# A change to a kernel

A Trainium2 kernel in Tile for eight cores. Each change is traced through the code before it is run; then its result is given, and at the end why.

## The inputs

From the reference program:

~~~python
D_MODEL = 2048
BATCH = 1
SEQ = 512
DEPTH = 1
MIX_WIDTH = D_MODEL
FOURIER_HEAD_DIM = 128
FOURIER_HEADS = (MIX_WIDTH // 2) // FOURIER_HEAD_DIM
FOURIER_WIDTH = FOURIER_HEADS * FOURIER_HEAD_DIM
GMLP_HEAD_DIM = 128
GMLP_HEADS = (MIX_WIDTH - FOURIER_WIDTH) // GMLP_HEAD_DIM
GMLP_WIDTH = GMLP_HEADS * GMLP_HEAD_DIM
CHUNK = 128
IN_WIDTH = FOURIER_WIDTH + 2 * GMLP_WIDTH
D_FF = (-(-8 * D_MODEL // (3 * 256))) * 256
EPS = 1e-6
kernel_name = "hybrid_fnet_gmlp_encoder_block"
_drawn_inputs = setup_float32
def setup_float32(seed: int = 0) -> dict:
    key = jax.random.key(0)
    ks = jax.random.split(key, 16)
    f32 = jnp.float32
    L = DEPTH
    x = jax.random.normal(ks[0], (BATCH, SEQ, D_MODEL), f32)
    norm_mix = 1.0 + 0.02 * jax.random.normal(ks[1], (L, D_MODEL), f32)
    w_in = jax.random.normal(ks[2], (L, D_MODEL, IN_WIDTH), f32) * D_MODEL ** -0.5
    w_fourier = jax.random.normal(ks[3], (L, FOURIER_HEADS, FOURIER_HEAD_DIM, FOURIER_HEAD_DIM), f32) * FOURIER_HEAD_DIM ** -0.5
    sgu_norm = 1.0 + 0.02 * jax.random.normal(ks[4], (L, GMLP_WIDTH), f32)
    w_spatial = jax.random.normal(ks[5], (L, GMLP_HEADS, CHUNK, CHUNK), f32) * CHUNK ** -0.5
    b_spatial = 1.0 + 0.02 * jax.random.normal(ks[6], (L, GMLP_HEADS, CHUNK), f32)
    w_out = jax.random.normal(ks[7], (L, MIX_WIDTH, D_MODEL), f32) * MIX_WIDTH ** -0.5
    norm_ffn = 1.0 + 0.02 * jax.random.normal(ks[8], (L, D_MODEL), f32)
    w_gate = jax.random.normal(ks[9], (L, D_MODEL, D_FF), f32) * D_MODEL ** -0.5
    w_up = jax.random.normal(ks[10], (L, D_MODEL, D_FF), f32) * D_MODEL ** -0.5
    w_down = jax.random.normal(ks[11], (L, D_FF, D_MODEL), f32) * D_FF ** -0.5
    norm_final = 1.0 + 0.02 * jax.random.normal(ks[12], (D_MODEL,), f32)
    return {"x": x, "norm_mix": norm_mix, "w_in": w_in, "w_fourier": w_fourier,
            "sgu_norm": sgu_norm, "w_spatial": w_spatial, "b_spatial": b_spatial,
            "w_out": w_out, "norm_ffn": norm_ffn, "w_gate": w_gate, "w_up": w_up,
            "w_down": w_down, "norm_final": norm_final}
def setup_float32(seed=0):
    import zlib
    import numpy as np
    out = dict(_drawn_inputs(seed))
    spreads = {}
    factors = {'norm_mix': 3.354,
     'sgu_norm': 24.09,
     'b_spatial': 22.946,
     'norm_ffn': 13.978,
     'norm_final': 8.474}
    for name, (base, spread) in spreads.items():
        noise = np.random.default_rng([zlib.crc32(name.encode()), seed]).standard_normal(out[name].shape)
        drawn = base * np.exp(spread * noise) if base else spread * noise
        out[name] = __import__('jax').numpy.asarray(drawn.astype(out[name].dtype))
    for name, factor in factors.items():
        out[name] = (out[name] * factor).astype(out[name].dtype)
    return out
def setup_inputs():
    return {k: jnp.asarray(v).astype(jnp.bfloat16) for k, v in setup_float32(0).items()}
~~~

## The kernel

This version passes the check below.

~~~python
import numpy as np
import ml_dtypes
import concourse.bass as bass
from concourse import mybir
from concourse.replica_groups import get_hbm_peer
BF = mybir.dt.bfloat16
F32 = mybir.dt.float32
I32 = mybir.dt.int32
AF = mybir.ActivationFunctionType
ALU = mybir.AluOpType
ET = mybir.EngineType
ALL = ("core_a", "core_b", "hbm")
COLS = ("hbm", "core_a", "core_b")
GROUPS = [list(range(8))]
D = 2048
EPS = 1e-6
HS = 257
def input_shard_spec():
    return {
        "x": (None, None, "hbm"),
        "w_in": (None, "hbm", None),
        "norm_mix": (None, "hbm"),
        "w_fourier": (None, ALL, None, None),
        "sgu_norm": (None, ALL),
        "w_spatial": (None, ALL, None, None),
        "b_spatial": (None, ALL, None),
        "w_out": (None, None, COLS),
        "w_gate": (None, None, ALL),
        "w_up": (None, None, ALL),
        "w_down": (None, None, COLS),
        "norm_ffn": (None, COLS),
        "norm_final": (COLS,),
    }
def kernel(tc, ins, outs):
    nc = tc.nc
    out = outs[0]
    x = ins["x"]
    w_in = ins["w_in"]
    kk = [np.concatenate([[256], np.arange(0, 256, 4)]), np.arange(2, 256, 4), np.concatenate([np.arange(1, 256, 4), np.arange(3, 256, 4)])]
    sign = np.where(kk[2] % 4 == 1, -1.0, 1.0)[None, :]
    co, si = ([f(2.0 * np.pi * ((np.arange(128)[:, None] * k[None, :]) % 512) / 512.0) for k in kk] for f in (np.cos, np.sin))
    cs_np = np.concatenate([co[0], si[0], co[1], si[1], co[2], sign * si[2], si[2], -sign * co[2]], axis=1)
    d = np.arange(128)
    ang = 2.0 * np.pi * ((d[:, None] * d[None, :]) % 128) / 128.0
    dft_np = np.concatenate([np.cos(ang), np.sin(ang), cs_np], axis=1).astype(ml_dtypes.bfloat16)
    dft_d = nc.inline_tensor(dft_np, name="dft")
    NDFT = dft_np.shape[1]
    with (
        tc.tile_pool(name="const", bufs=1) as cp,
        tc.tile_pool(name="dram", bufs=1, space=bass.MemoryType.DRAM) as dp,
        tc.tile_pool(name="ps", bufs=1, space=bass.MemoryType.PSUM) as pp,
    ):
        dft = cp.tile([128, NDFT], BF, name="dft")
        ch = dft[:, 0:256]
        ident_t = cp.tile([128, 128], BF, name="ident_t")
        ident = ident_t[:]
        gains = cp.tile([8, 128], BF, name="gains")
        gffn = cp.tile([128, 2], BF, name="gffn")
        gF = cp.tile([128, 2], F32, name="gF")
        gT = cp.tile([128, 8], F32, name="gT")
        wf = cp.tile([128, 128], BF, name="wf")
        wsp = cp.tile([128, 128], BF, name="wsp")
        wspT = cp.tile([128, 128], BF, name="wspT")
        chwf = cp.tile([128, 384], BF, name="chwf")
        b_bc = cp.tile([128, 128], BF, name="b_bc")
        g_sgu_b = cp.tile([128, 1], BF, name="g_sgu_b")
        g_sgu = cp.tile([128, 1], F32, name="g_sgu")
        gfin = cp.tile([128, 256], BF, name="gfin")
        ones = cp.tile([128, 128], BF, name="ones")
        warm = cp.tile([128, 512], BF, name="warm")
        wj = cp.tile([128, 4], F32, name="wj")
        nhalf = cp.tile([128, 4], F32, name="nhalf")
        epst = cp.tile([128, 1], F32, name="epst")
        wgu = cp.tile([128, 16, 1408], BF, name="wgu")
        wd = cp.tile([128, 5, 8, 256], BF, name="wd")
        wdh = cp.tile([128, 4, 256], BF, name="wdh")
        x2a = [cp.tile([128, 8, 512], BF, name=f"x2a{c}") for c in range(2)]
        x2own = [cp.tile([128, 512], BF, name=f"x2own{c}") for c in range(2)]
        ssx_all = cp.tile([128, 8, 4], F32, name="ssx_all")
        ss2_all = cp.tile([128, 8, 4], F32, name="ss2_all")
        sq2 = [cp.tile([128, 512], BF, name=f"sq2{c}") for c in range(2)]
        ss2own = cp.tile([128, 4], F32, name="ss2own")
        ssv_all = cp.tile([128, 8, 4], F32, name="ssv_all")
        ssv = cp.tile([128, 4], F32, name="ssv")
        rstd_bc = cp.tile([128, 512], F32, name="rstd_bc")
        rstd_v = rstd_bc[:].rearrange("p (q t) -> p t q", t=4)
        row1 = dp.tile([1, 512], F32, name="row1")
        rstd2_bc = cp.tile([128, 512], F32, name="rstd2_bc")
        rstd2_v = rstd2_bc[:].rearrange("p (q t) -> p t q", t=4)
        def bank(i, shape=(128, 512), dtype=F32, name=None):
            return pp.tile(list(shape), dtype, tag=f"b{i}", name=name or f"bank{i}")
        def rsqrt_mean(dst, src, n, tmp, cols):
            nc.vector.tensor_scalar(out=tmp, in0=src, scalar1=1.0 / n, scalar2=EPS, op0=ALU.mult, op1=ALU.add)
            return nc.gpsimd.tensor_tensor(out=dst, in0=tmp, in1=nhalf[:, 0:cols], op=ALU.pow)
        with tc.manual_schedule():
            nc.vector.memset(ones[:], 1.0)
            nc.vector.memset(nhalf[:], -0.5)
            nc.vector.memset(epst[:], EPS)
            nc.gpsimd.affine_select(out=ident, in_=ones[:], pattern=[[-1, 128]], compare_op=ALU.is_equal, fill=0.0, base=0, channel_multiplier=1)
            with tc.tile_pool(name="p1", bufs=1) as p1:
              mixf = p1.tile([128, 8, 512], BF, name="mixf")
              mixg = p1.tile([128, 8, 512], BF, name="mixg")
              other = {z: p1.tile([128, 512], BF, name=f"other_{z}") for z in "va"}
              other_u = [p1.tile([128, 256], BF, name=f"other_u{b}") for b in range(2)]
              with tc.collective(
                    replica_groups=GROUPS,
                    shared_outs=[ssx_all[:], ssv_all[:], mixf[:], mixg[:], x2a[0][:], x2a[1][:]] + [o[:] for o in other.values()] + [o[:] for o in other_u],
                    sems=12,
                    stream="a",
              ) as cc:
                wo = p1.tile([128, 16, 256], BF, name="wo")
                yf = p1.tile([128, 513], BF, name="yf")
                yg = p1.tile([128, 512], BF, name="yg")
                xs = p1.tile([128, 4, 1024], BF, name="xs")
                xo = p1.tile([128, 2, 512], BF, name="xo")
                xoG = p1.tile([128, 2, 512], F32, name="xoG")
                xT = p1.tile([128, 8, 512], BF, name="xT")
                wz = {z: p1.tile([128, 8, 256], BF, name=f"w_{z}") for z in "vua"}
                part = {z: p1.tile([128, 2, 512], BF, name=f"part_{z}") for z in "va"}
                part_u = [p1.tile([128, 2, 256], BF, name=f"part_u{b}") for b in range(2)]
                rad = p1.tile([128, 4, 128], BF, name="rad")
                gev = p1.tile([128, 2, 128], BF, name="gev")
                sqj = [p1.tile([128, 256], BF, name=f"sqj{t}") for t in range(4)]
                ssx = p1.tile([128, 4], F32, name="ssx")
                sst = p1.tile([128, 4], F32, name="sst")
                rstd = p1.tile([128, 4], F32, name="rstd")
                a_sb = p1.tile([128, 4, 128], BF, name="a_sb")
                v_pre = p1.tile([128, 4, 128], F32, name="v_pre")
                v_sb = p1.tile([128, 4, 128], BF, name="v_sb")
                vn = p1.tile([128, 4, 128], BF, name="vn")
                uv_c = p1.tile([128, HS], BF, name="uv_c")
                uv_s = p1.tile([128, HS], BF, name="uv_s")
                ut = [p1.tile([128, 256], F32, name=f"ut{b}") for b in range(2)]
                uT = p1.tile([128, 512], BF, name="uT")
                tmpv = p1.tile([128, 4], F32, name="tmpv")
                rstdv = p1.tile([128, 4], F32, name="rstdv")
                svb = p1.tile([128, 512], BF, name="svb")
                x2g = [p1.tile([128, 512], BF, name=f"x2g{c}") for c in range(2)]
                grp_a = nc.scalar.partition_id() // 2
                for k in (0, 2):
                    nc.scalar.dma_start(out=wz["a"][:, k:k + 2, :], in_=w_in[0].rearrange("(k p) n -> p k n", p=128)[:, k:k + 2, bass.ds(grp_a * 256, 256)])
                nc.scalar.activation(wj[:], nhalf[:], AF.Gelu_apprx_tanh)
                nc.vector.memset(warm[:], 0.0)
                wps = bank(2, name="wps")
                for i in range(5):
                    nc.tensor.matmul(wps[:], lhsT=warm[:, 0:128], rhs=warm[:], start=True, stop=True)
                wiv = w_in[0].rearrange("(k p) n -> p k n", p=128)
                xv = x[0].rearrange("(t p) d -> p t d", p=128)
                wov = ins["w_out"][0].rearrange("(k p) n -> p k n", p=128)
                wgv = ins["w_gate"][0].rearrange("(h g c p) n -> p c g h n", p=128, c=2, h=2)
                wuv = ins["w_up"][0].rearrange("(h g c p) n -> p c g h n", p=128, c=2, h=2)
                wgu_v = wgu[:].rearrange("p (c g h) n -> p c g h n", c=2, h=2)
                def after(dma, gate):
                    tc.add_manual_dep(dma.ins, gate.ins.name, mybir.DependencyInfo(mybir.DependencyClass.Sync, mybir.DependencyReason.DATA), reason="load order")
                def load(out_, in_, gate=None):
                    dma = nc.sync.dma_start(out=out_, in_=in_)
                    if gate is not None:
                        after(dma, gate)
                def load_gu(c, h, cols, src, lo, hi, gate=None):
                    load(wgu_v[:, c, :, h, cols:cols + hi - lo], src[:, c, :, h, lo:hi], gate)
                def load_first(c, h, gate=None):
                    load_gu(c, h, 640, wgv, 0, 64, gate)
                    load_gu(c, h, 0, wgv, 64, 448)
                    load_gu(c, h, 704, wuv, 0, 320)
                def load_rest(c, gate=None, hs=range(2)):
                    for h in hs:
                        load_gu(c, h, 384, wgv, 448, 704, gate)
                        load_gu(c, h, 1024, wuv, 320, 704)
                def load_x(j):
                    nc.sync.dma_start(out=xs[:, :, j * 256:(j + 1) * 256], in_=xv[:, :, j * 256:(j + 1) * 256])
                load_x(0)
                nc.sync.dma_start(out=gains[:], in_=ins["norm_mix"][0, :].rearrange("(k p) -> k p", p=128))
                load_x(1)
                load_x(2)
                grp = nc.sync.partition_id() // 2
                pid_v = nc.vector.partition_id()
                half_v = pid_v % 2
                grp_v = pid_v // 2
                def load_w(z, k0, n, gate=None):
                    load(wz[z][:, k0:k0 + n, :], wiv[:, k0:k0 + n, bass.ds(grp * 256 + {"a": 0, "u": 1024, "v": 2048}[z], 256)], gate)
                load_x(3)
                load_w("a", 4, 4)
                load_w("v", 0, 4)
                load_w("v", 4, 4)
                def send_pair(key, dst, src):
                    sem = cc.sems[key]
                    for arm in tc.SwitchCoreId([ET.Pool], n=128):
                        peer = get_hbm_peer(arm.pa)
                        cc.remote_dma(dst, src(1 - arm.logical % 2), remote_sem=sem, pid=peer.peer_pid,
                                      routing_id=peer.peer_routing_id, dma_engine_mask=peer.peer_dma_mask)
                    cc.wait_inc(sem, 16, acquire=[dst])
                def send(dst, src, sem):
                    return cc.remote_dma_broadcast_einops(dst, src, remote_sem=cc.sems[sem], repeat="R p f -> S p R f")
                def gather(dst, src, sem):
                    cc.wait_inc(cc.sems[sem], send(dst, src, sem), acquire=[dst])
                gps = bank(3, (128, 8), BF, name="gps")
                a_ps = [bank(i, (128, 2, 256), name="a_ps") for i in (0, 1)]
                v_ps = [bank(i, (128, 256), name="v_ps") for i in (2, 3)]
                def transposes(k):
                    tp = bank(4 + k % 4, (128, 512), BF, name="tp")
                    for t in range(4):
                        nc.tensor.transpose(tp[:, t * 128:(t + 1) * 128], xs[:, t, k * 128:(k + 1) * 128], ident)
                    if k % 2:
                        nc.scalar.copy(xT[:, k, :], tp[:])
                    else:
                        nc.vector.tensor_copy(xT[:, k, :], tp[:])
                    if k == 0:
                        nc.tensor.transpose(gps[:], gains[:], ident_t[0:8, 0:8])
                        nc.vector.tensor_copy(gT[:], gps[:])
                def gain(z, ks):
                    for k in ks:
                        nc.vector.tensor_scalar(out=wz[z][:, k, :], in0=wz[z][:, k, :], scalar1=gT[:, k:k + 1], scalar2=None, op0=ALU.mult)
                def mm_a(k):
                    gain("a", [k])
                    for t in range(4):
                        nc.tensor.matmul(a_ps[t // 2][:, t % 2, :], lhsT=xT[:, k, t * 128:(t + 1) * 128], rhs=wz["a"][:, k, :], start=(k == 0 and t % 2 == 0), stop=(k == 7), skip_group_check=True)
                def mm_v(ts):
                    for k in range(8):
                        for t in ts:
                            nc.tensor.matmul(v_ps[t][:], lhsT=xT[:, k, t * 128:(t + 1) * 128], rhs=wz["v"][:, k, :], start=(k == 0), stop=(k == 7))
                def mm_u(b, k):
                    for e in range(2):
                        nc.tensor.matmul(u_ps[b][:, e, :], lhsT=wz["u"][:, k, e * 128:(e + 1) * 128], rhs=xT[:, k, b * 256:(b + 1) * 256], start=(k == 0 and e == 0), stop=(k == 7), skip_group_check=True)
                def evac(z, t, src, on_act):
                    dst = part[z][:].rearrange("p e (t d) -> p e t d", t=4)[:, :, t, :]
                    src = src.rearrange("p (e d) -> p e d", e=2)
                    if on_act:
                        return nc.scalar.activation(dst, src, AF.Copy, scale=rstd[:, t:t + 1])
                    return nc.vector.tensor_scalar(out=dst, in0=src, scalar1=rstd[:, t:t + 1], scalar2=None, op0=ALU.mult)
                def send_part(key, z):
                    send_pair(key, other[z][:], lambda e: part[z][:, e, :])
                def own(dst, z, lo=0, hi=512):
                    nc.vector.tensor_tensor(out=dst, in0=part[z][:, bass.ds(half_v, 1), lo:hi].rearrange("p e n -> p (e n)"), in1=other[z][:, lo:hi], op=ALU.add)
                for step in ("t0", "t1", "t2", "a0", "t3", "a1", "t4", "t5", "a2", "a3", "t6", "t7", "a4", "a5", "a6", "a7"):
                    k = int(step[1])
                    if step == "t5":
                        for t in range(4):
                            if t % 2:
                                gate = nc.scalar.activation(sqj[t][:], xs[:, t, bass.ds(grp_a * 256, 256)], AF.Square, accum_out=ssx[:, t:t + 1])
                            else:
                                own_x = xs[:, t, bass.ds(grp_v * 256, 256)]
                                nc.vector.scalar_tensor_tensor(out=sqj[t][:], in0=own_x, scalar=1.0, in1=own_x, op0=ALU.mult, op1=ALU.mult, accum_out=ssx[:, t:t + 1])
                        gather(ssx_all[:], ssx[:], 4)
                        load(dft[:], dft_d[:, :])
                        load(wf[:], ins["w_fourier"][0, 0], gate)
                        nc.sync.dma_start(out=wsp[:], in_=ins["w_spatial"][0, 0])
                        load_w("u", 0, 4)
                        load_w("u", 4, 4)
                        load(wo[:, 0:4, :], wov[:, 0:4, :])
                    if step[0] == "t":
                        transposes(k)
                    else:
                        mm_a(k)
                gain("v", range(4))
                nc.vector.tensor_reduce(out=sst[:], in_=ssx_all[:].rearrange("p r t -> p t r"), axis=mybir.AxisListType.X, op=ALU.add)
                rsqrt_mean(rstd[:], sst[:], D, sst[:], 4)
                gain("v", range(4, 8))
                nc.vector.tensor_copy(xo[:], xT[:, bass.ds(grp_v * 2, 2), :])
                nc.sync.dma_start(out=row1[0, :].rearrange("(q t) -> q t", t=4), in_=rstd[:])
                for t in (0, 2, 1, 3):
                    gate = evac("a", t, a_ps[t // 2][:, t % 2, :], t < 2)
                send_part(0, "a")
                load(wo[:, 4:8, :], wov[:, 4:8, :], gate)
                load(wo[:, 8:16, :], wov[:, 8:16, :])
                nc.sync.dma_start(out=b_bc[:], in_=ins["b_spatial"][0, 0:1, :].to_broadcast([128, 128]))
                nc.sync.dma_start(out=gffn[:], in_=ins["norm_ffn"][0, :].rearrange("(k p) -> p k", p=128))
                nc.sync.dma_start(out=g_sgu_b[:], in_=ins["sgu_norm"][0, :].rearrange("(p o) -> p o", o=1))
                mm_v((0, 1))
                gain("u", range(8))
                for t in (0, 1):
                    evac("v", t, v_ps[t][:], t == 0)
                cw = bank(6, (128, 256), name="cw")
                nc.tensor.matmul(cw[:, 0:128], lhsT=ch[:, 0:128], rhs=wf[:], start=True, stop=True)
                nc.tensor.matmul(cw[:, 128:256], lhsT=ch[:, 128:256], rhs=wf[:], start=True, stop=True)
                nc.scalar.activation(chwf[:, 0:256], cw[:], AF.Copy, scale=1.0 / 256.0)
                nc.scalar.activation(chwf[:, 256:384], cw[:, 128:256], AF.Copy, scale=-1.0 / 256.0)
                v_ps += [bank(i, (128, 256), name="v_ps") for i in (4, 5)]
                mm_v((2, 3))
                own(a_sb[:].rearrange("p t d -> p (t d)"), "a")
                nc.vector.tensor_tensor(out=rad[:, 0:2, :], in0=a_sb[:, 0:2, :], in1=a_sb[:, 2:4, :], op=ALU.add)
                nc.vector.tensor_tensor(out=rad[:, 2:4, :], in0=a_sb[:, 0:2, :], in1=a_sb[:, 2:4, :], op=ALU.subtract)
                nc.vector.tensor_tensor(out=gev[:, 0, :], in0=rad[:, 0, :], in1=rad[:, 1, :], op=ALU.add)
                nc.vector.tensor_tensor(out=gev[:, 1, :], in0=rad[:, 0, :], in1=rad[:, 1, :], op=ALU.subtract)
                for t in (2, 3):
                    gate = evac("v", t, v_ps[t][:], t == 2)
                send_part(1, "v")
                load(rstd_bc[:], row1[0:1, :].to_broadcast([128, 512]), gate)
                psc = bank(0, (128, HS), name="psc")
                pss = bank(1, (128, HS), name="pss")
                def dft_mm(ps, i):
                    def mm(c0, n, lhsT, col, start, stop):
                        nc.tensor.matmul(ps[:, c0:c0 + n], lhsT=lhsT, rhs=dft[:, 256 + col:256 + col + n], start=start, stop=stop, skip_group_check=True)
                    mm(0, 65, gev[:, 0, :], 65 * i, True, False)
                    mm(65, 64, gev[:, 1, :], 130 + 64 * i, False, False)
                    mm(129, 128, rad[:, 2, :], 258 + 256 * i, False, False)
                    mm(129, 128, rad[:, 3, :], 386 + 256 * i, False, True)
                dft_mm(psc, 0)
                nc.scalar.copy(uv_c[:], psc[:])
                dft_mm(pss, 1)
                nc.vector.tensor_copy(uv_s[:], pss[:])
                u_ps = [bank(7, (128, 2, 256), name="u_ps")] + [bank(i, (128, 1, 256), name="u_ps") for i in (2, 3)]
                for k in range(3):
                    mm_u(0, k)
                psm = bank(6, (128, HS), name="psm")
                psp = bank(4, (128, HS), name="psp")
                nc.tensor.matmul(psm[:], lhsT=chwf[:, 0:128], rhs=uv_c[:], start=True, stop=False)
                nc.tensor.matmul(psp[:], lhsT=chwf[:, 0:128], rhs=uv_c[:], start=True, stop=False)
                nc.tensor.matmul(psm[:], lhsT=chwf[:, 256:384], rhs=uv_s[:], start=False, stop=True)
                nc.tensor.matmul(psp[:], lhsT=chwf[:, 128:256], rhs=uv_s[:], start=False, stop=True)
                by_k = "p (j lo hi) -> p hi lo j"
                of_ps = "p (hi lo j) -> p hi lo j"
                nc.scalar.copy(yf[:, 0:256].rearrange(by_k, lo=2, hi=2), psm[:, 1:257].rearrange(of_ps, lo=2, hi=2))
                nc.scalar.copy(yf[:, 512:256:-1].rearrange(by_k, lo=2, hi=2), psp[:, 1:257].rearrange(of_ps, lo=2, hi=2))
                nc.scalar.copy(yf[:, 256:257], psm[:, 0:1])
                gather(mixf[:, :, 0:256], yf[:, 0:256], 3)
                for b in range(2):
                    own(v_pre[:, 2 * b:2 * b + 2, :].rearrange("p t d -> p (t d)"), "v", 256 * b, 256 * b + 256)
                    nc.scalar.activation(v_sb[:, 2 * b:2 * b + 2, :], v_pre[:, 2 * b:2 * b + 2, :], AF.Gelu_apprx_tanh)
                for t in range(4):
                    gate = nc.vector.scalar_tensor_tensor(out=sqj[t][:, 0:128], in0=v_sb[:, t, :], scalar=1.0, in1=v_sb[:, t, :], op0=ALU.mult, op1=ALU.mult, accum_out=ssv[:, t:t + 1])
                gather(ssv_all[:], ssv[:], 5)
                load_gu(0, 0, 640, wgv, 0, 64, gate)
                mixf_inc = send(mixf[:, :, 256:512], yf[:, 256:512], 6)
                for k in range(3, 8):
                    mm_u(0, k)
                def u_part(b, e):
                    src = u_ps[b + e][:, 0, :] if b else u_ps[0][:, e, :]
                    return nc.vector.tensor_tensor(out=part_u[b][:, e, :].rearrange("p (t q) -> p t q", t=2), in0=src.rearrange("p (t q) -> p t q", t=2),
                                                   in1=rstd_v[:, 2 * b:2 * b + 2, :], op=ALU.mult)
                u_part(0, 0)
                u_part(0, 1)
                nc.vector.tensor_reduce(out=tmpv[:], in_=ssv_all[:].rearrange("p r t -> p t r"), axis=mybir.AxisListType.X, op=ALU.add)
                rsqrt_mean(rstdv[:], tmpv[:], 1024, tmpv[:], 4)
                nc.vector.tensor_copy(g_sgu[:], g_sgu_b[:])
                for e in range(2):
                    for k in range(8):
                        nc.tensor.matmul(u_ps[1 + e][:, 0, :], lhsT=wz["u"][:, k, e * 128:(e + 1) * 128], rhs=xT[:, k, 256:512], start=(k == 0), stop=(k == 7))
                    gate = u_part(1, e)
                for arm in tc.SwitchCoreId([ET.Pool], n=128):
                    peer = get_hbm_peer(arm.pa)
                    for b in range(2):
                        cc.remote_dma(other_u[b][:], part_u[b][:, 1 - arm.logical % 2, :], remote_sem=cc.sems[2 * b], pid=peer.peer_pid,
                                      routing_id=peer.peer_routing_id, dma_engine_mask=peer.peer_dma_mask)
                cc.wait_inc(cc.sems[6], mixf_inc, acquire=[mixf[:, :, 256:512]])
                for b in range(2):
                    cc.wait_inc(cc.sems[2 * b], 16, acquire=[other_u[b][:]])
                load_gu(0, 0, 0, wgv, 64, 448, gate)
                wt = bank(5, (128, 128), BF, name="wt")
                nc.tensor.transpose(wt[:], wsp[:], ident)
                nc.scalar.copy(wspT[:], wt[:])
                nc.scalar.copy(gF[:], gffn[:])
                for t in range(4):
                    if t % 2:
                        nc.scalar.activation(vn[:, t, :], v_sb[:, t, :], AF.Copy, scale=rstdv[:, t:t + 1])
                    else:
                        nc.vector.tensor_scalar(out=vn[:, t, :], in0=v_sb[:, t, :], scalar1=rstdv[:, t:t + 1], scalar2=None, op0=ALU.mult)
                ops = {(0, 0): 0, (0, 1): 4, (1, 0): 1, (1, 1): 6}
                ops = {ch_: bank(i, (128, 256), name="ops") for ch_, i in ops.items()}
                order = [(0, 0), (1, 0), (0, 1), (1, 1)]
                def proj(c, h, mix, base, stop=False, rs=range(8)):
                    for r in rs:
                        nc.tensor.matmul(ops[c, h][:], lhsT=wo[:, base + r, c * 128:(c + 1) * 128], rhs=mix[:, r, h * 256:h * 256 + 256], start=(base == 0 and r == 0), stop=(stop and r == 7), skip_group_check=True)
                proj(0, 0, mixf, 0)
                proj(1, 0, mixf, 0, rs=range(3))
                sv = bank(7, name="sv")
                for t in range(4):
                    nc.tensor.matmul(sv[:, t * 128:(t + 1) * 128], lhsT=vn[:, t, :], rhs=wspT[:], start=True, stop=True)
                proj(1, 0, mixf, 0, rs=range(3, 8))
                for b in range(2):
                    sl = slice(b * 256, b * 256 + 256)
                    nc.vector.tensor_tensor(out=ut[b][:], in0=part_u[b][:, bass.ds(half_v, 1), :].rearrange("p e n -> p (e n)"), in1=other_u[b][:], op=ALU.add)
                    nc.scalar.activation(uT[:, sl], ut[b][:], AF.Gelu_apprx_tanh)
                    nc.vector.scalar_tensor_tensor(
                        out=svb[:, sl].rearrange("p (n q) -> p n q", n=2), in0=sv[:, sl].rearrange("p (n q) -> p n q", n=2),
                        scalar=g_sgu[:], in1=b_bc[:].unsqueeze(1).to_broadcast([128, 2, 128]), op0=ALU.mult, op1=ALU.add)
                    gate = nc.vector.tensor_tensor(out=yg[:, sl], in0=svb[:, sl], in1=uT[:, sl], op=ALU.mult)
                    gather(mixg[:, :, sl], yg[:, sl], 7 + b)
                for c in range(2):
                    nc.vector.tensor_scalar(out=xoG[:, c, :], in0=xo[:, c, :], scalar1=gF[:, c:c + 1], scalar2=None, op0=ALU.mult)
                proj(0, 1, mixf, 0)
                proj(1, 1, mixf, 0)
                load_gu(0, 0, 704, wuv, 0, 320, gate)
                for c, h in order:
                    sl = slice(h * 256, h * 256 + 256)
                    proj(c, h, mixg, 8, stop=True)
                    gate = nc.vector.scalar_tensor_tensor(out=x2g[c][:, sl], in0=ops[c, h][:], scalar=gF[:, c:c + 1], in1=xoG[:, c, sl], op0=ALU.mult, op1=ALU.add)
                    if c == 0:
                        gather(x2a[0][:, :, sl], x2g[0][:, sl], 9 + h)
                    if (c, h) == (0, 1):
                        inc = send(x2a[1][:, :, 0:256], x2g[1][:, 0:256], 11)
                    if (c, h) == (1, 1):
                        inc += send(x2a[1][:, :, 256:512], x2g[1][:, 256:512], 11)
                        cc.wait_inc(cc.sems[11], inc, acquire=[x2a[1][:]])
                    nc.vector.tensor_tensor(out=x2own[c][:, sl], in0=ops[c, h][:], in1=xo[:, c, sl], op=ALU.add)
                    nc.scalar.activation(sq2[c][:, sl], x2own[c][:, sl], AF.Square)
                    if (c, h) == (0, 0):
                        load_gu(0, 1, 640, wgv, 0, 64, gate)
                        load_gu(0, 1, 0, wgv, 64, 448)
                    if (c, h) == (0, 1):
                        load_gu(0, 1, 704, wuv, 0, 320, gate)
                for h in range(2):
                    load_first(1, h, gate)
            with tc.tile_pool(name="p2", bufs=1, reuse_waits="tile") as p2:
                acth = p2.tile([64, 8, 512], BF, name="acth")
                acth2 = p2.tile([128, 4, 512], BF, name="acth2")
                acta = [p2.tile([128, 8, 512], BF, name=f"acta{b}") for b in range(5)]
                fin = [p2.tile([128, 8, 256], BF, name=f"fin{t}") for t in range(4)]
                ss2 = p2.tile([128, 4], F32, name="ss2")
                rstd2 = p2.tile([128, 4], F32, name="rstd2")
                row2 = dp.tile([1, 512], F32, name="row2")
                tgs = [p2.tile([128, 512], F32, name=f"tg{i}") for i in range(2)]
                sgs = [p2.tile([128, 512], BF, name=f"sg{i}") for i in range(2)]
                tus = [p2.tile([128, 512], BF, name=f"tu{i}") for i in range(2)]
                acts = [p2.tile([128, 512], BF, name=f"act{i}") for i in range(2)]
                pay = [p2.tile([128, 256], BF, name=f"pay{t}") for t in range(4)]
                fss = p2.tile([128, 8], F32, name="fss")
                fss_all = p2.tile([128, 4, 8, 3], F32, name="fss_all")
                x2b = p2.tile([128, 2, 4, 4, 32], BF, name="x2b")
                x2t = p2.tile([128, 4, 2, 128], BF, name="x2t")
                dsum = [p2.tile([128, 256], F32, name=f"dsum{t}") for t in range(4)]
                junk = p2.tile([128, 256], F32, name="junk")
                fs = p2.tile([128, 4], F32, name="fs")
                frs = p2.tile([128, 4], F32, name="frs")
                with tc.collective(
                    replica_groups=GROUPS,
                    shared_outs=[ss2_all[:], fss_all[:], acth[:]] + [a[:] for a in acta] + [f[:] for f in fin],
                    sems=12,
                    stream="a",
                ) as cc:
                    load_rest(0)
                    def send(dst, src, sem):
                        return cc.remote_dma_broadcast_einops(dst, src, remote_sem=cc.sems[sem], repeat="R p f -> S p R f")
                    def gather(sem, *pairs):
                        inc = sum(send(dst, src, sem) for dst, src in pairs)
                        cc.wait_inc(cc.sems[sem], inc, acquire=[dst for dst, _ in pairs])
                    late = {2: [], 3: []}
                    width = [1, 1, 2, 3]
                    def gu_mm(ps, kind, k, start, stop, sl=slice(0, 512)):
                        if kind == "h":
                            w = wgu[:, k, 640:768]
                        else:
                            g, b = kind
                            w = wgu[:, k, g * 768 + b * 128:g * 768 + b * 128 + 128]
                        nc.tensor.matmul(ps[:, sl], lhsT=w, rhs=x2a[k // 8][:, k % 8, sl], start=start, stop=stop, skip_group_check=True)
                    def by_t(ap):
                        return ap.rearrange("p (t q) -> p t q", t=4)
                    def finish_h(ps):
                        nc.vector.tensor_tensor(out=by_t(tgs[0][0:64]), in0=by_t(ps[0:64]), in1=rstd2_v[0:64], op=ALU.mult)
                        nc.scalar.activation(sgs[0][0:64], tgs[0][0:64], AF.Silu)
                        nc.vector.tensor_tensor(out=by_t(tus[0][0:64]), in0=by_t(ps[64:128]), in1=rstd2_v[64:128], op=ALU.mult)
                        nc.vector.tensor_tensor(out=acts[0][0:64], in0=sgs[0][0:64], in1=tus[0][0:64], op=ALU.mult)
                        inc = cc.remote_dma_broadcast_einops(acth[:], acts[0][0:64], remote_sem=cc.sems[0], repeat="R p f -> S p R f")
                        cc.wait_inc(cc.sems[0], inc, acquire=[acth[:]])
                        av = acth[:].rearrange("p (r two) f -> p r two f", two=2)
                        nc.sync.dma_start(out=acth2[0:64], in_=av[:, :, 0, :])
                        nc.sync.dma_start(out=acth2[64:128], in_=av[:, :, 1, :])
                    def finish_pair(b, g_ps, u_ps):
                        i = (b + 1) % 2
                        nc.vector.tensor_tensor(out=by_t(tgs[i][:]), in0=by_t(g_ps[:]), in1=rstd2_v, op=ALU.mult)
                        nc.scalar.activation(sgs[i][:], tgs[i][:], AF.Silu)
                        nc.vector.tensor_tensor(out=by_t(tus[i][:]), in0=by_t(u_ps[:]), in1=rstd2_v, op=ALU.mult)
                        nc.vector.tensor_tensor(out=acts[i][:], in0=sgs[i][:], in1=tus[i][:], op=ALU.mult)
                        inc = cc.remote_dma_broadcast_einops(acta[b][:], acts[i][:], remote_sem=cc.sems[1 + b], repeat="R p f -> S p R f")
                        cc.wait_inc(cc.sems[1 + b], inc, acquire=[acta[b][:]])
                    bk = {"h": 2, (0, 0): 3, (1, 0): 5, (0, 1): 7, (1, 1): 0, (0, 2): 4, (1, 2): 1, (0, 3): 2, (1, 3): 3, (0, 4): 5, (1, 4): 7}
                    ps = {}
                    first = ["h", (0, 0), (1, 0), (0, 1), (1, 1), (0, 2)]
                    for kind in first:
                        ps[kind] = bank(bk[kind], name="gu")
                    for slots, h in (((0, 2, 4, 6), 0), ((0, 2, 4, 6), 1), ((1, 3, 5, 7), 0), ((1, 3, 5, 7), 1)):
                        for k in slots:
                            for kind in first:
                                gu_mm(ps[kind], kind, k, k == 0 and h == 0, False, slice(h * 256, h * 256 + 256))
                        if h == 0 and slots[0] == 1:
                            st = bank(1, (128, 4), name="st")
                            for t in range(4):
                                for c in range(2):
                                    nc.tensor.matmul(st[:, t:t + 1], lhsT=sq2[c][:, t * 128:(t + 1) * 128], rhs=ones[:, 0:1], start=(c == 0), stop=(c == 1))
                            nc.vector.tensor_copy(ss2own[:], st[:])
                            gather(11, (ss2_all[:], ss2own[:]))
                    gate = nc.vector.tensor_reduce(out=ss2[:], in_=ss2_all[:].rearrange("p r t -> p t r"), axis=mybir.AxisListType.X, op=ALU.add)
                    gate2 = rsqrt_mean(rstd2[:], ss2[:], D, ss2[:], 4)
                    nc.scalar.dma_start(out=row2[0, :].rearrange("(q t) -> q t", t=4), in_=rstd2[:])
                    nc.scalar.dma_start(out=rstd2_bc[:], in_=row2[0:1, :].to_broadcast([128, 512]))
                    load_rest(1, gate, [0])
                    load_rest(1, gate2, [1])
                    nc.sync.dma_start(out=gfin[:], in_=ins["norm_final"][:].rearrange("(o n) -> o n", o=1).to_broadcast([128, 256]))
                    wdv = ins["w_down"][0].rearrange("(r q) n -> q r n", q=704)
                    wdhv = ins["w_down"][0].rearrange("(r two q) n -> two q r n", two=2, q=704)
                    nc.sync.dma_start(out=wdh[0:64, :, :], in_=wdhv[0, 0:64])
                    nc.sync.dma_start(out=wdh[64:128, :, :], in_=wdhv[1, 0:64])
                    for b in range(5):
                        nc.sync.dma_start(out=wd[:, b, :, :], in_=wdv[64 + b * 128:192 + b * 128])
                    for k in range(8, 16):
                        for kind in first:
                            gu_mm(ps[kind], kind, k, False, k == 15)
                    finish_h(ps["h"])
                    finish_pair(0, ps[(0, 0)], ps[(1, 0)])
                    finish_pair(1, ps[(0, 1)], ps[(1, 1)])
                    for kind in [(1, 2), (0, 3), (1, 3), (0, 4), (1, 4)]:
                        ps[kind] = bank(bk[kind], name="gu")
                        for k in range(16):
                            gu_mm(ps[kind], kind, k, k == 0, k == 15)
                        if kind[0] == 1:
                            b = kind[1]
                            finish_pair(b, ps[(0, b)], ps[(1, b)])
                        if kind == (1, 2):
                            for c in range(2):
                                nc.vector.transpose(out=x2b[:, c].rearrange("p t j b -> p (t j b)"), in_=x2own[c][:])
                            for i in range(4):
                                for j in range(4):
                                    nc.vector.tensor_copy(x2t[32 * j:32 * j + 32, :, :, 32 * i:32 * i + 32].rearrange("p t c b -> p c t b"), x2b[32 * i:32 * i + 32, :, :, j, :])
                    osball = p2.tile([128, 4, 2, 4, 256], BF, name="osball")
                    blocks = [(0, 0, 256, 0), (1, 0, 256, 6), (2, 0, 128, 4), (2, 128, 256, 1), (3, 0, 128, 2), (3, 128, 208, 3), (3, 208, 256, 5)]
                    tail = [5, 6]
                    dps = [bank(b, (128, hi - lo), name="dps")[:] for t, lo, hi, b in blocks]
                    def residual(i):
                        t, lo, hi, _ = blocks[i]
                        for c in range(2):
                            a, b = max(lo, c * 128), min(hi, c * 128 + 128)
                            if a < b:
                                nc.tensor.matmul(dps[i][:, a - lo:b - lo], lhsT=x2own[c][:, t * 128:(t + 1) * 128], rhs=ident[:, a - c * 128:b - c * 128], start=(a == lo), stop=False, skip_group_check=True)
                    steps = [(acth2, wdh, j) for j in range(4)] + [(acta[b], wd[:, b], r) for b in range(5) for r in range(8)]
                    def down(i, k0=0, k1=44):
                        t, lo, hi, _ = blocks[i]
                        if i in tail and k0 == 0:
                            residual(i)
                        for k in range(k0, k1):
                            act, w, j = steps[k]
                            nc.tensor.matmul(dps[i], lhsT=act[:, j, t * 128:(t + 1) * 128], rhs=w[:, j, lo:hi], start=(k == 0 and i not in tail), stop=(k == 43), skip_group_check=True)
                    def send_out(i):
                        t, lo, hi, _ = blocks[i]
                        p0 = [0, 1, 2, 4][t]
                        col = p0 + (lo >= 128) + (lo > 128)
                        tot = dps[i]
                        if i not in tail:
                            tot = dsum[t][:, lo:hi]
                            nc.vector.tensor_tensor(out=tot, in0=dps[i], in1=x2t[:, t].rearrange("p c n -> p (c n)")[:, lo:hi], op=ALU.add)
                        nc.scalar.activation(junk[:, lo:hi], tot, AF.Square, accum_out=fss[:, col:col + 1])
                        w = width[t]
                        stat = (fss_all[:, t, :, 0:w], fss[:, p0:p0 + w])
                        if t == 3 and hi == 256:
                            gather(10, stat)
                        scaled = nc.vector.tensor_tensor(out=pay[t][:, lo:hi], in0=tot, in1=gfin[:, lo:hi], op=ALU.mult)
                        data = (fin[t][:, :, lo:hi], pay[t][:, lo:hi])
                        if t < 2:
                            gather(6 + t, stat, data)
                            return scaled
                        if t == 2 and hi == 256:
                            late[t].append(send(*stat, 8))
                        late[t].append(send(*data, 6 + t))
                        if hi == 256:
                            cc.wait_inc(cc.sems[6 + t], sum(late[t]), acquire=[fin[t][:]] + ([stat[0]] if t == 2 else []))
                        return scaled
                    def stats(t):
                        nc.vector.tensor_reduce(out=fs[:, t:t + 1], in_=fss_all[:, t, :, 0:width[t]], axis=mybir.AxisListType.XY, op=ALU.add)
                        nc.scalar.activation(fs[:, t:t + 1], fs[:, t:t + 1], AF.Sqrt, scale=1.0 / D, bias=epst[:])
                        nc.vector.reciprocal(frs[:, t:t + 1], fs[:, t:t + 1])
                    def store(queue, t, h, g0, g1, gate=None):
                        dma = queue.dma_start(out=out[0, t * 128:(t + 1) * 128, h * 1024 + g0 * 256:h * 1024 + g1 * 256],
                                              in_=osball[:, t, h, g0:g1].rearrange("p g n -> p (g n)"))
                        if gate is not None:
                            after(dma, gate)
                    def finish_out(t):
                        src = fin[t][:].rearrange("p (g h) n -> p g h n", h=2)
                        rs = frs[:, t:t + 1]
                        nc.scalar.activation(osball[:, t, 1, 3 - (t < 3):4], src[:, 3 - (t < 3):4, 1, :], AF.Copy, scale=rs)
                        pieces = [(1, 0, 2), (0, 0, 4), (1, 2, 3)] if t == 3 else [(0, 0, 4), (1, 0, 2)]
                        queues = [nc.sync, nc.scalar]
                        for h, g0, g1 in pieces:
                            nc.vector.tensor_scalar(out=osball[:, t, h, g0:g1], in0=src[:, g0:g1, h, :], scalar1=rs, scalar2=None, op0=ALU.mult)
                            if t == 3 and queues:
                                store(queues.pop(0), t, h, g0, g1)
                        if t == 3:
                            store(nc.sync, t, 1, 2, 4)
                        else:
                            store(nc.sync, t, 0, 0, 4)
                            if t < 2:
                                store(nc.sync, t, 1, 0, 4)
                    for i, (t, lo, hi, _) in enumerate(blocks):
                        if i == 0:
                            down(0, 0, 36)
                            down(1, 0, 4)
                            down(0, 36)
                        else:
                            down(i, 4 if i == 1 else 0)
                        if i == 4:
                            stats(2)
                        gate = send_out(i)
                        if i in (0, 2):
                            stats(i // 2)
                        if i in (0, 2, 4):
                            finish_out(i // 2)
                    store(nc.sync, 2, 1, 0, 4, gate)
                    stats(3)
                    finish_out(3)
~~~

## The check

Each version is built for the chip and then run in the instruction-level simulator with its race detector on. The run must end, and the outputs must be finite and agree with the reference within bounds. A version can fail by a data race, a semaphore race, a deadlock, NaN or inf, wrong values, a read of memory that it has not written, or a refusal by the build. The simulator fills memory that was never written with NaN and refuses most reads of bytes that still belong to an earlier tile. Tile gives a tile its slot at its first write; tiles of one tag take their slots in the order in which the code first writes them, while other ready work may be reordered; a deadlock over slots is found when the kernel is built.

## Change 1, to the kernel above

~~~diff
--- before.py
+++ after.py
@@ -57,7 +57,7 @@
         gains = cp.tile([8, 128], BF, name="gains")
         gffn = cp.tile([128, 2], BF, name="gffn")
         gF = cp.tile([128, 2], F32, name="gF")
-        gT = cp.tile([128, 8], F32, name="gT")
+        gT = cp.tile([128, 8], BF, name="gT")
         wf = cp.tile([128, 128], BF, name="wf")
         wsp = cp.tile([128, 128], BF, name="wsp")
         wspT = cp.tile([128, 128], BF, name="wspT")
@@ -205,13 +205,17 @@
                     else:
                         nc.vector.tensor_copy(xT[:, k, :], tp[:])
                     if k == 0:
+                        nc.vector.tensor_copy(gT[:], gps[:])
+                        gain("a", 0, 2)
+                        gain("a", 4, 2, nc.gpsimd)
+                        gain("a", 6, 2, nc.gpsimd)
+                    if k == 2:
+                        gain("a", 2, 2)
+                    if k == 0:
                         nc.tensor.transpose(gps[:], gains[:], ident_t[0:8, 0:8])
-                        nc.vector.tensor_copy(gT[:], gps[:])
-                def gain(z, ks):
-                    for k in ks:
-                        nc.vector.tensor_scalar(out=wz[z][:, k, :], in0=wz[z][:, k, :], scalar1=gT[:, k:k + 1], scalar2=None, op0=ALU.mult)
+                def gain(z, k, n, engine=nc.vector):
+                    engine.tensor_tensor(out=wz[z][:, k:k + n, :], in0=wz[z][:, k:k + n, :], in1=gT[:, k:k + n].unsqueeze(2).to_broadcast([128, n, 256]), op=ALU.mult)
                 def mm_a(k):
-                    gain("a", [k])
                     for t in range(4):
                         nc.tensor.matmul(a_ps[t // 2][:, t % 2, :], lhsT=xT[:, k, t * 128:(t + 1) * 128], rhs=wz["a"][:, k, :], start=(k == 0 and t % 2 == 0), stop=(k == 7), skip_group_check=True)
                 def mm_v(ts):
@@ -251,10 +255,10 @@
                         transposes(k)
                     else:
                         mm_a(k)
-                gain("v", range(4))
+                gain("v", 0, 4)
                 nc.vector.tensor_reduce(out=sst[:], in_=ssx_all[:].rearrange("p r t -> p t r"), axis=mybir.AxisListType.X, op=ALU.add)
                 rsqrt_mean(rstd[:], sst[:], D, sst[:], 4)
-                gain("v", range(4, 8))
+                gain("v", 4, 4)
                 nc.vector.tensor_copy(xo[:], xT[:, bass.ds(grp_v * 2, 2), :])
                 nc.sync.dma_start(out=row1[0, :].rearrange("(q t) -> q t", t=4), in_=rstd[:])
                 for t in (0, 2, 1, 3):
@@ -266,7 +270,8 @@
                 nc.sync.dma_start(out=gffn[:], in_=ins["norm_ffn"][0, :].rearrange("(k p) -> p k", p=128))
                 nc.sync.dma_start(out=g_sgu_b[:], in_=ins["sgu_norm"][0, :].rearrange("(p o) -> p o", o=1))
                 mm_v((0, 1))
-                gain("u", range(8))
+                gain("u", 0, 4)
+                gain("u", 4, 4, nc.gpsimd)
                 for t in (0, 1):
                     evac("v", t, v_ps[t][:], t == 0)
                 cw = bank(6, (128, 256), name="cw")
~~~

### Trace

1. The diff, hunk by hunk.
 - Hunk 1: `gT` changes from `F32` to `BF`, shape `[128, 8]`, in pool `cp`.
 - Hunk 2, in `transposes(k)`: at `k == 0` the lines `nc.vector.tensor_copy(gT[:], gps[:])`, `gain("a", 0, 2)`, `gain("a", 4, 2, nc.gpsimd)` and `gain("a", 6, 2, nc.gpsimd)` now stand in front of the `nc.tensor.transpose(gps[:], gains[:], ...)`, which moved into a second `if k == 0`. At `k == 2`, `gain("a", 2, 2)` is added. It touches `gps` (tag `b3`), `gT` and `wz["a"]`.
 - Hunk 2, further: `gain(z, k, n, engine)` becomes one `tensor_tensor` with `in1` broadcast from `gT`. `mm_a` loses its own `gain("a", [k])`.
 - Hunk 3: `gain("v", range(4))` and `gain("v", range(4, 8))` become `gain("v", 0, 4)` and `gain("v", 4, 4)`.
 - Hunk 4: `gain("u", range(8))` becomes one call on Vector for slots 0–3 and one on GpSimd for slots 4–7.

2. Hunk 1, dtype. `gps` is `bank(3, (128, 8), BF, name="gps")`, so the copy to `gT` is bf16 to bf16 and loses nothing. The old `tensor_scalar` took fp32 pointer scalars. The new `tensor_tensor` reads bf16 for both inputs and writes bf16. The gains start as bf16 inputs, so the product rounds as before. Closed by `gains = cp.tile([8, 128], BF, name="gains")`.

3. Hunk 2, order of the write and read of `gps`. In the old code, at `k == 0`, the sequence was `nc.tensor.transpose(gps[:], gains[:], ident_t[0:8, 0:8])` and then `nc.vector.tensor_copy(gT[:], gps[:])`. In the new code the copy is traced first and the transpose after it. Question: does anything write `gps` before the copy?
 - `gps = bank(3, (128, 8), BF, name="gps")` only names the tile.
 - `transposes(0)` writes `tp = bank(4 + 0 % 4, ...)`, bank 4, and copies it into `xT[:, 0, :]`. It does not touch bank 3.
 - The warm-up matmuls write `wps = bank(2, name="wps")`, bank 2, which is another tag.
 - `transposes(k)` is called first from the step loop with "t0", so no earlier call has filled `gps`.
 The first access to `gps` in program order is therefore the read in `tensor_copy(gT[:], gps[:])`.

4. Could the tracking turn this round, so that the copy waits for the later transpose? Tile records dependencies from the access history as the instructions are traced. A read traced before a write gives a write-after-read edge from the copy to the transpose, never a read-after-write edge from the transpose to the copy. The kernel is also under `tc.manual_schedule()`, and the traced order carries the data flow. The copy thus executes on PSUM bytes of bank 3 that no instruction in this kernel has written.

5. How that read shows itself. `gps` is a tile of tag `b3` with `bufs=1`; it is the first tile of that tag to be made, with `v_ps` on bank 3 made afterwards. A tile gets its slot at its first write, and here the first access is a read, so the tile has no slot or writer when the copy is traced. Either the build objects to reading a tile before any write, or the simulator finds memory that was never written. Memory never written is filled with NaN, and the check names a read of unwritten memory as a failure of its own. Both rest on the same fault: `gps` is read before it is written.

6. What would follow if the read were let through. `gT` would hold NaN, `gain("a", 0, 2)` would multiply `wz["a"][:, 0:2, :]` by it, and `a_ps` would be NaN from `mm_a(0)`. So NaN is a consequence rather than the first event. Finite wrong values are not expected, since nothing finite has been put into bank 3.

7. Hunk 2, other points. The closure `gain` is defined after `transposes` in the text, but `transposes` is first called in the step loop, after both definitions, so the name resolves. Are the slots of `"a"` scaled before `mm_a` reads them? Steps run t0, t1, t2, a0, t3, a1, ..., a2. Slots 0–1 and 4–7 are traced at t0 and slots 2–3 at t2, and a0 comes after t2. Every `mm_a(k)` follows its gain. Slots 0–3 are loaded by `nc.scalar.dma_start(out=wz["a"][:, k:k + 2, :], ...)` and 4–7 by `load_w("a", 4, 4)`, both traced before the loop. Coverage of 0–7 is complete, each slot once.

8. Engine legality of the new operand. `gain` on `nc.gpsimd` reads `wz["a"]` and `gT`, both in SBUF, and writes SBUF. The Trainium skill's GPSIMD page allows elementwise work on SBUF and forbids PSUM; no PSUM operand is passed. `in1` is `gT[:, k:k + n].unsqueeze(2).to_broadcast([128, n, 256])`, shape 128 × n × 256, which matches `wz[z][:, k:k + n, :]`. Two SBUF inputs start at partition 0, the same quadrant, so the Vector hang condition is not met. The in-place output equals `in0` exactly.

9. Hunks 3 and 4. `gain("v", 0, 4)` and `gain("v", 4, 4)` cover slots 0–7 of `wz["v"]`, before `mm_v((0, 1))`. The `u` pair covers 0–7, with Vector on 0–3 and GpSimd on 4–7, disjoint bytes; `mm_u` comes later in the trace, so Tile's read-after-write edges apply. These close.

10. Weighing. The added order inside `transposes(0)` is the one fault, and it is met on every schedule, since the copy precedes the transpose in the trace and the only edge between them points the other way. It is met before anything else in the chain can go wrong. The forecast is a read of memory that was never written, with NaN further along as the less likely label, and a build refusal as a further possibility.

Verdict before the run: it reads memory that it has not written, or goes out of bounds (chance of passing: 3 in 100).

### Result

The version read memory that it had not written, or went out of bounds.

~~~text
concourse.bass_interp.WorkerFailure: Worker process crashed during simulation: 1 (exit code 1), 2 (exit code 1), 3 (exit code 1), 4 (exit code 1), 5 (exit code 1), 6 (exit code 1), 7 (exit code 1), 8 (exit code 1)
Worker 1 raised RuntimeError: Attempt to read data for psum tensor gps_217 (id: 2) accessed memory that's uninitialized
(The other workers' errors are in this exception's `raised`, and on stderr.)
~~~

## Trying a fix

Step 3 of the trace found this fault: the copy `nc.vector.tensor_copy(gT[:], gps[:])` is traced before the transpose that fills `gps`. The message names psum tensor `gps_217` as uninitialized, which is that read. The repair must put the transpose of `gains` ahead of the copy and the three gains at `k == 0`.

~~~diff
--- before.py
+++ after.py
@@ -206,4 +206,5 @@
                         nc.vector.tensor_copy(xT[:, k, :], tp[:])
                     if k == 0:
+                        nc.tensor.transpose(gps[:], gains[:], ident_t[0:8, 0:8])
                         nc.vector.tensor_copy(gT[:], gps[:])
                         gain("a", 0, 2)
@@ -212,6 +213,4 @@
                     if k == 2:
                         gain("a", 2, 2)
-                    if k == 0:
-                        nc.tensor.transpose(gps[:], gains[:], ident_t[0:8, 0:8])
                 def gain(z, k, n, engine=nc.vector):
                     engine.tensor_tensor(out=wz[z][:, k:k + n, :], in0=wz[z][:, k:k + n, :], in1=gT[:, k:k + n].unsqueeze(2).to_broadcast([128, n, 256]), op=ALU.mult)
~~~

With the transpose first, the copy waits for it and `gT` holds the gains before any multiply reads it. The batched gains, the bf16 `gT` and the GpSimd share all stay. `gps` still precedes `v_ps` on tag `b3`, so the slot order is that of the passing kernel. What remains is the broadcast operand on GpSimd and the bf16 products, which the failed run may not have reached; both look legal and round as before. Chance of passing: 91 in 100.

The patched version passed the check.

The pass confirms that the moved transpose was the fault. It also shows that the batched gains, the bf16 `gT` and the GpSimd shares pass together; none was tested alone, and the patched version was not run on a chip. The patch cures the fault: the restored wait is the one that the data flow needs, and of the change only the reordering of the transpose and the copy is taken back.

## Why change 1 failed

The deciding rule is that Tile takes its edges from accesses in traced order, so a read does not wait for a write traced after it. It comes from how Tile tracks tiles, and the check refuses this copy's read of unwritten memory. Before the change the transpose line stood directly above the copy, which protected `gT`.

A chip would be harmed too (not run): the Trainium skill's PSUM page says that PSUM data persist across executes and read 0.0 in a fresh process, so `gT` would hold stale values or zeros, and every gain on `wz` would be wrong.

The trace in hindsight. Step 3 decided it: it listed the earlier PSUM writers and found the copy to be the first access to `gps`; step 4 gave the direction of the edge. Both hold. Step 5 left open whether the build or the simulator would object; the failing run settles that the build produced a program and the simulator refused the read. Step 7's coverage of slots 0 to 7 and step 9's split of `u` recount correctly, and the patched version keeps both.

To carry over. When a change moves a consumer and its producer within one traced block, check that the producer's line still stands before the consumer's: Tile orders by traced order and does not turn a read that comes first into a wait for a later write.
